# A change to a kernel

A Trainium2 kernel in raw Bass. Each change is traced through the code before it is run; then its result is given, and at the end why.

## The inputs

From the reference program:

~~~python
D_MODEL = 1024
BATCH = 1
SEQ = 512
DEPTH = 2
BLOCK = 128
A_WIDTH = D_MODEL // 2
A_HEAD_DIM = 64
A_HEADS = A_WIDTH // A_HEAD_DIM
A_KV_HEADS = A_HEADS // 4
WINDOW = 128
B_WIDTH = D_MODEL - A_WIDTH
SSM_GROUP = 16
SSM_GROUPS = B_WIDTH // SSM_GROUP
SSM_STATE = 64
DT_MIN = 0.001
DT_MAX = 0.1
C_WIDTH = D_MODEL
C_HEADS = A_HEADS
C_HEAD_DIM = C_WIDTH // C_HEADS
C_KV_HEADS = C_HEADS // 4
IDX_HEADS = 8
IDX_DIM = 64
TOPK_MAX = 256
NUM_BUCKETS = 32
REL_MAX_DIST = 1024
EPS = 1e-6
NEG_INF = -1e30
EVEN_SPLITS = (A_WIDTH, A_KV_HEADS * A_HEAD_DIM, A_KV_HEADS * A_HEAD_DIM, A_WIDTH, B_WIDTH, B_WIDTH)
ODD_SPLITS = (C_WIDTH, C_KV_HEADS * C_HEAD_DIM, C_KV_HEADS * C_HEAD_DIM, C_WIDTH,
              IDX_HEADS * IDX_DIM, IDX_DIM, IDX_HEADS)
N_EVEN = (DEPTH + 1) // 2
N_ODD = DEPTH // 2
HEAD_DIM = 64
N_HEADS_TOTAL = D_MODEL // HEAD_DIM
N_MEM_HEADS = 4
N_MIX_HEADS = N_HEADS_TOTAL - N_MEM_HEADS
D_MIX = N_MIX_HEADS * HEAD_DIM
MEM_TOKENS = 256
D_FF = 2816
def setup_inputs(seed=0):
    out = dict(first_inputs(seed))
    for name, value in second_inputs(seed + 1).items():
        if name != "x":
            out[name + "_2"] = value
    return out
def setup_inputs(seed=0):
    import zlib
    import numpy as np
    out = dict(_drawn_inputs(seed))
    spreads = {}
    factors = {'norm_g': 3.103,
     'ev_q_norm_g': 8.0,
     'ev_k_norm_g': 8.0,
     'ev_sinks': 4.864,
     'ev_ssm_log_dt': 3.827,
     'ev_ssm_a_re': 200.0,
     'ev_ssm_a_im': 3.757,
     'ev_ssm_b_re': 4.757,
     'ev_ssm_b_im': 4.728,
     'ev_ssm_c_re': 4.676,
     'ev_ssm_c_im': 4.864,
     'ev_glu_b': 8.0,
     'od_q_norm_g': 8.0,
     'od_k_norm_g': 8.0,
     'norm_mem_2': 4.65,
     'conv_b_2': 18.815,
     'norm_ffn_2': 3.645,
     'b_forget_2': 54.024}
    for name, (base, spread) in spreads.items():
        noise = np.random.default_rng([zlib.crc32(name.encode()), seed]).standard_normal(out[name].shape)
        drawn = base * np.exp(spread * noise) if base else spread * noise
        out[name] = __import__('jax').numpy.asarray(drawn.astype(out[name].dtype))
    for name, factor in factors.items():
        out[name] = (out[name] * factor).astype(out[name].dtype)
    return out
~~~

## The kernel

This version passes the check below. Parts that the changes do not touch are left out, as marked.

~~~python
import math
from contextlib import ExitStack
import numpy as np
import concourse.bass as bass
from concourse import mybir
F32 = mybir.dt.float32
F32R = mybir.dt.float32r
BF16 = mybir.dt.bfloat16
I32 = mybir.dt.int32
ALU = mybir.AluOpType
ACT = mybir.ActivationFunctionType
P = 128
S = 512
T = S // P
D = 1024
KD = D // P
EPS = 1e-6
NEG = -1e30
BIG = 3e38
MAGIC = 12582912.0
AH, AD, AKV = 8, 64, 2
CH, CD, CKV = 8, 128, 2
IH, ID = 8, 64
TOPK = 128
G, GH, GP = 32, 16, 64
ST = G * GP // P
FH, FD = 12, 64
# ... lines 28 to 32 left out
BX = 640
C_NORM_G, C_MIX, C_MEM, C_FFN, C_GLU, C_SKIP, C_EQ, C_EK, C_OQ, C_OK = 0, 16, 32, 48, 64, 72, 76, 77, 78, 79
C_CONV = 80
C_COLS = C_CONV + 2 * 176
RAW, SPLIT, SLOT, PIECE = 2, 3, 2048, 512
# ... lines 38 to 50 left out
class Weights:
    def __init__(self, ctx, nc):
        self.slots = []
        self.raw = ctx.enter_context(nc.sbuf_tensor("w_raw", [P, RAW, SLOT], F32))
        self.hi = ctx.enter_context(nc.sbuf_tensor("w_hi", [P, SPLIT, SLOT], F32R))
        self.lo = ctx.enter_context(nc.sbuf_tensor("w_lo", [P, SPLIT, SLOT], F32R))
        self.loaded = [ctx.enter_context(nc.semaphore(f"w_loaded{i}")) for i in range(RAW)]
        self.hi_done = ctx.enter_context(nc.semaphore("w_hi_done"))
        self.split_done = ctx.enter_context(nc.semaphore("w_split_done"))
        self.used = ctx.enter_context(nc.semaphore("w_used"))
# ... lines 61 to 64 left out
    def add(self, kk, nn, pieces):
        self.slots.append((kk, nn, pieces))
        r = (len(self.slots) - 1) % RAW
        self.arrived[r] += 16 * len(pieces)
        self.need.append(self.arrived[r])
    def load(self, sp, until):
        for n in range(self.sent, min(len(self.slots), until + RAW + SPLIT)):
            kk, nn, pieces = self.slots[n]
            if n >= RAW:
                sp.wait_ge(self.split_done, n - RAW + 1)
            dst = self.raw[:, n % RAW, 0:kk * nn].rearrange("p (k n) -> p k n", k=kk)
            for c, src in pieces:
                sp.dma_start(dst[:, :, c:c + src.shape[2]], src).then_inc(self.loaded[n % RAW], 16)
            self.sent = n + 1
    def split(self, pool, until):
        for n in range(self.cut, min(len(self.slots), until + SPLIT)):
# ... lines 81 to 86 left out
            for c in range(0, size, PIECE):
                ins = pool.tensor_scalar(hi[:, c:min(c + PIECE, size)], raw[:, c:min(c + PIECE, size)], 1.0, 1.0, ALU.mult, ALU.mult)
            ins.then_inc(self.hi_done, 1)
            pool.wait_ge(self.hi_done, n + 1)
            for c in range(0, size, PIECE):
                ins = pool.tensor_tensor(lo[:, c:min(c + PIECE, size)], raw[:, c:min(c + PIECE, size)], hi[:, c:min(c + PIECE, size)].bitcast(F32), ALU.subtract)
# ... lines 93 to 98 left out
def block_kernel(nc, t, out):
    ctx = ExitStack()
    with ctx:
        sb = lambda name, shape, dt=F32: ctx.enter_context(nc.sbuf_tensor(name, shape, dt))
        sig = lambda name: Signal(ctx, nc, name)
        W = Weights(ctx, nc)
        def tiles(w, k0, kk):
            return w[k0 * P:(k0 + kk) * P, :].rearrange("(k p) n -> p k n", p=P)
        def wide(w, c0, width, kd=KD):
            first = len(W.slots)
            for c in range(c0, c0 + width, 256):
                n = min(256, c0 + width - c)
                W.add(kd, n, [(0, tiles(w, 0, kd)[:, :, c:c + n])])
            return first
        def deep(w, k_first, k_tiles):
            first = len(W.slots)
            for half in range(2):
                for k in range(k_first, k_first + k_tiles, 4):
                    kk = min(4, k_first + k_tiles - k)
                    W.add(kk, 512, [(0, tiles(w, k, kk)[:, :, half * 512:half * 512 + 512])])
            return first
        ev, od, fox, dil = t["ev_w_in"][0], t["od_w_in"][0], t["w_in_fox_2"][0], t["w_in_dil_2"][0]
        AW, CW, FW = AH * AD, CH * CD, FH * FD
# ... lines 122 to 130 stand in the diff
            W.add(4, 512, [(0, tiles(t["ev_glu_w"][0], 0, 4)[:, :, half * 512:half * 512 + 512])])
        w = deep(t["ev_w_out"][0], 0, KD)
        w_ev_out = [[w, w + 1], [w + 2, w + 3]]
        w_od_qi = [wide(od, 2 * CW + 512, 256), 0]
        w_od_ki = len(W.slots)
        ki0 = 2 * CW + 512 + IH * ID
        W.add(KD, ID + IH, [(0, tiles(od, 0, KD)[:, :, ki0:ki0 + ID + IH])])
# ... lines 138 to 150 left out
        HALF = FC // 2
# ... lines 152 to 184 left out
        eps_col = sb("eps_col", [P, 1])
# ... lines 186 to 188 left out
        ps = ctx.enter_context(nc.psum_tensor("ps", [P, 8, 512], F32))
# ... lines 190 to 199 left out
        sem = lambda name: ctx.enter_context(nc.semaphore(name))
# ... lines 201 to 226 left out
            def add(self, dve, half, tile):
                if tile < T - 1:
                    dve.wait_ge(self.summed.s, self.summed.at(3 * half + tile + 1))
                else:
                    dve.wait_ge(W.used, self.slots[half][-1] + 1)
                hv = h[:, tile, half * 512:half * 512 + 512]
                dve.tensor_tensor(hv, hv, ps[:, self.banks[half][tile], :], ALU.add).then_inc(self.added.s, 1)
# ... lines 234 to 249 left out
        class Seam:
# ... lines 251 to 254 left out
            def bank(self, k):
# ... lines 256 to 297 left out
            def scalar(self, act):
                link = linker(act, act_link)
                normed = self.normed
                def scaled(tile):
# ... lines 302 to 308 left out
                    act.activation(seam_stat[:, 1, tile:tile + 1], seam_stat[:, 0, tile:tile + 1], ACT.Sqrt, scale=1.0 / D,
                                   bias=eps_col[:, 0:1]).then_inc(self.rooted.s, 1)
                    act.wait_ge(self.inverted.s, self.inverted.at(tile + 1))
                    act.activation(normed[:, tile % 2, :], h[:, tile, :], ACT.Copy,
                                   scale=seam_stat[:, 2, tile:tile + 1]).then_inc(self.scaled.s, 1)
                def hi(half):
                    for k in range(4, KD):
                        act.wait_ge(self.turned.s, self.turned.at(4 * half + k // 2 + 1))
                        act.activation(self.x(x_hi, k, half), self.bank(k), ACT.Copy,
                                       scale=col[:, self.gain + k:self.gain + k + 1]).then_inc(self.hi_ready.s, 1)
# ... lines 319 to 338 left out
                def add(tile):
                    if self.out is not None:
                        self.out.add(dve, 1, tile)
# ... lines 342 to 360 left out
        class EvenLayer:
            Q = 4
            C = S // Q
            N = 4 * T
            def __init__(self):
                self.at = at_a
                place = at_a
                self.normed = place("a_normed", 30, [P, 2, D])
                self.q, self.k = place("a_q", 0, [P, 4, S]), place("a_k", 8, [P, 2, S])
# ... lines 370 to 376 stand in the diff
                self.tm = place("s_tm", 66, [P, 4, 4, 32])
                self.bb = place("s_bb", 68, [P, 2, S])
                self.wrk = place("s_turns", 72, [P, S])
# ... lines 380 to 385 stand in the diff
                self.cs = nc.alloc_sbuf_tensor_at("s_cs", [P, 2, 4, S], F32, offset=h_at)
                self.time = place("s_time", 74, [P, self.C])
                self.y_hi, self.y_lo = place("y_hi", 30, [P, 4, S], F32R), place("y_lo", 38, [P, 4, S], F32R)
                self.gb, self.val, self.gat = place("gate_b", 46, [P, 4, S]), place("glu_val", 54, [P, 4, S]), place("glu_gate", 22, [P, 4, S])
                self.window = place("window", 68, [P, AH, 2 * P])
                self.L, self.PT = place("a_L", 76, [P, 4, 2 * P]), place("a_PT", 80, [P, 2, 7 * P])
                self.stat = soft_stat
                self.bucket, self.rel = place("bucket", 0, [NB, BX]), place("rel", 2.5, [NB, AH])
                self.neg, self.brow = place("neg_rows", 2.75, [AH, 2, BX]), place("brow", 7.75, [AH, 2, BX])
                self.ident_in, self.cols_in, self.ssm_in, self.bc_in, self.rel_in, self.sink_in = (
                    sem("a_" + n) for n in ("ident_in", "cols_in", "ssm_in", "bc_in", "rel_in", "sink_in"))
                self.time_in, self.sum_in, self.eps_ready, self.zeroed, self.bias_made, self.brow_ready, self.rows_stored = (
                    sem("a_" + n) for n in ("time_in", "sum_in", "eps_ready", "zeroed", "bias_made", "brow_ready", "rows_stored"))
                self.window_in, self.h_in, self.sin_asked, self.sin_ready, self.b_ready, self.b_spread = (
                    sem("a_" + n) for n in ("window_in", "h_in", "sin_asked", "sin_ready", "b_ready", "b_spread"))
                self.c_ready, self.c_spread, self.turns_ready, self.table_ready, self.t_made, self.t_ready = (
                    sem("a_" + n) for n in ("c_ready", "c_spread", "turns_ready", "table_ready", "t_made", "t_ready"))
                self.v_made, self.v_first, self.v_free, self.X_ready, self.y_made, self.y_ready, self.gelu_done = (
                    sem("a_" + n) for n in ("v_made", "v_first", "v_free", "X_ready", "y_made", "y_ready", "gelu_done"))
                self.split_y, self.block_done, self.evacuated, self.squared, self.sq_summed, self.root_ready = (
                    sem("a_" + n) for n in ("split_y", "block_done", "evacuated", "squared", "sq_summed", "root_ready"))
                self.inv_ready, self.spread, self.spread_free, self.scored, self.logged, self.expd = (
# ... lines 408 to 428 stand in the diff
                        return self.att_hi[:, k, :], self.att_lo[:, k, :]
# ... lines 430 to 435 stand in the diff
                slot = self.units[m][0]
                return slot != "t" and all(u[0] != slot for u in self.units[m + 1:])
            def told(self, m):
                return sum(not self.ends(i) for i in range(4, m + 1))
            def sync(self, sp):
# ... lines 441 to 446 left out
                W.load(sp, -RAW - SPLIT + 2)
# ... lines 448 to 450 left out
                W.load(sp, w_ev_q)
                sp.wait_ge(self.rows_stored, 32)
# ... lines 453 to 459 stand in the diff
            def load_tables(self, act):
                for dst, src, arrival in ((self.rel[:, :], "rel_bias", self.rel_in), (self.bucket[:, :], "c_bucket", self.rel_in),
# ... lines 462 to 464 left out
            def load_more(self, sp):
                for dst, src, arrival in ((self.ub[:, 1, :, :], "l_b", self.bc_in), (self.uc[:, 1, :, :], "l_c", self.bc_in),
# ... lines 467 to 469 left out
            def gpsimd(self, pool):
                pool.memset(self.ca[:, :, :, :], 0.0)
                pool.memset(self.inv[:, :], 0.0)
                pool.memset(self.bb[:, :, :], 0.0).then_inc(self.zeroed, 1)
            def tensor(self, pe):
                def dense(m):
                    slot, j, bank = self.units[m]
                    before = [i for i in range(m) if self.units[i][2] == bank]
                    if before:
                        pe.wait_ge(self.evacuated, before[-1] + 1)
                    if slot == "t":
                        power, part = divmod(j, 2)
                        pe.wait_ge(self.b_spread, 2 * power + 2)
                        pad = self.bb if power == 0 else self.ca[:, power - 1, :, :]
                        for k in range(4):
                            mm = pe.transpose(ps[:, bank, k * P:(k + 1) * P], pad[:, part, k * P:(k + 1) * P], ident[:, :])
                        mm.then_inc(self.block_done, 1)
                        return
                    if j == 0:
                        pe.wait_ge(W.split_done, slot + 1)
                    hi, lo = W.parts(slot)
                    if slot == w_ev_v:
# ... lines 492 to 495 left out
                        mm.then_inc(W.used, 1)
                        return
                    self.dense_part(pe, m, 0, KD)
                def end_states(k):
                    pe.wait_ge(self.evacuated, self.unit("t", 7) + 1)
                    if k >= 1:
                        pe.wait_ge(self.v_free, k)
                    for first in range(2):
                        if first:
                            pe.wait_ge(self.v_first, k + 1)
                        for part in range(2):
                            for s in range(self.Q):
                                for b in (first, first + 2):
                                    r = slice(32 * b, 32 * b + 32)
                                    c0 = 256 * (b % 2) + P * part
                                    mm = pe.matmul(ps[:, 4 + b // 2, c0:c0 + P], self.bt[r, 3 - s, part, k * P:(k + 1) * P],
                                                   self.u[r, k, s * P:(s + 1) * P], start=s == 0, stop=s == 3)
                        mm.then_inc(self.v_made if first else self.v_first, 1)
# ... lines 514 to 522 left out
                def outputs(k):
# ... lines 524 to 533 left out
                    for s in range(self.Q):
                        for part in range(2):
                            for b in range(4):
                                c0 = 128 * k + 32 * b
                                mm = pe.matmul(ps[32 * b:32 * b + 32, 6, s * P + 1:(s + 1) * P], self.ca[:, s + 1, part, c0:c0 + 32],
                                               self.X[:, k % 2, part, b * P:b * P + P - 1], start=False, stop=s == 3 and part == 1,
                                               skip_group_check=True)
# ... lines 541 to 551 stand in the diff
                        row = ident[:, 2 * i + e:2 * i + e + 1].to_broadcast([P, 64])
                        mm = pe.matmul(ps[64 * e:64 * e + 64, 3 + 4 * (i % 2), :], row, self.inv[:, :], start=True, stop=True)
                    mm.then_inc(self.spread, 1)
# ... lines 555 to 560 left out
                for m in range(4, 8):
                    dense(m)
# ... lines 563 to 590 stand in the diff
                slot, j, bank = self.units[m]
                hi, lo = W.parts(slot)
                for k in range(k0, k1):
                    mm = product(pe, ps[:, bank, :], [v[:, k, j * P:(j + 1) * P] for v in (hi, lo)], [v[:, k, :] for v in xs],
                                 k == 0, k == KD - 1, False)
                if k1 == KD:
                    mm.then_inc(W.used if self.ends(m) else self.block_done, 1)
            def keys(self, qb):
                return max(qb - 1, 0), qb + 1
            def attend(self, pe):
                def scores(s):
# ... lines 602 to 609 stand in the diff
                        r = slice(64 * e, 64 * e + 64)
                        pe.matmul(ps[:, e, 0:(k1 - k0) * P], self.q[r, pair, qb * P:(qb + 1) * P], self.k[r, pair // 2, k0 * P:k1 * P],
                                  start=True, stop=True).then_inc(self.scored, 1)
                def turn(s):
# ... lines 614 to 617 left out
                    for e in range(2):
                        pe.wait_ge(self.scaled, 2 * s + e + 1)
# ... lines 620 to 623 left out
                def values(pair):
# ... lines 625 to 627 left out
                    kv = pair // 2
# ... lines 629 to 635 left out
                def gated(n):
                    half, i = divmod(n, 4)
                    slot = w_glu + half
                    if i == 0:
                        pe.wait_ge(W.split_done, slot + 1)
# ... lines 641 to 647 stand in the diff
                    for k in range(4):
                        mm = product(pe, ps[:, 7 - 2 * (n % 2), :], [w[:, k, i * P:(i + 1) * P] for w in (hi, lo)],
                                     [self.y_hi[:, k, :], self.y_lo[:, k, :]], k == 0, k == 3, False)
                    mm.then_inc(W.used if i == 3 else self.glu_summed, 1)
                out_ = self.out
                scores(0)
                for s in range(self.N):
# ... lines 655 to 675 stand in the diff
                values(3)
                pe.wait_ge(W.split_done, out_.slots[0][0] + 1)
# ... lines 678 to 693 left out
            def scalar(self, act):
                link = linker(act, act_link)
                def evacuate(m, dst, func=ACT.Copy):
                    slot, j, bank = self.units[m]
                    if m < 4:
                        act.wait_ge(W.used, slot + 1)
                    elif self.ends(m):
                        act.wait_ge(W.used, slot + 1)
                    else:
                        act.wait_ge(self.block_done, self.told(m))
                    act.activation(dst, ps[:, bank, :], func).then_inc(self.evacuated, 1)
                def square(i, x):
                    act.wait_ge(self.evacuated, self.q_unit(i) + 1)
                    if i >= 2:
                        act.wait_ge(self.sq_summed, i - 1)
                    act.activation(self.sq[:, i % 2, :], x, ACT.Square).then_inc(self.squared, 1)
                def tables(k):
# ... lines 711 to 713 left out
                    act.activation(self.cs[:, 0, k, :], self.cs[:, 0, k, :], ACT.Sin, scale=-6.283185,
                                   bias=pih_col[:, 0:1]).then_inc(self.table_ready, 1)
                def spread(dst, src, done):
                    for g in range(2):
                        r = slice(64 * g, 64 * g + 64)
                        act.activation(dst[r, :, :].rearrange("p a (j g h) -> p a j g h", g=2, h=GH)[:, :, :, g, :],
                                       src[r, :, :].rearrange("p a (j h) -> p a j h", h=GH), ACT.Copy).then_inc(done, 1)
                self.load_tables(act)
                act.wait_ge(self.eps_ready, 1)
# ... lines 723 to 777 stand in the diff
                    k0, k1 = self.keys(qb)
                    w = (k1 - k0) * P
                    for e in range(2):
                        hd = 2 * pair + e
                        x, y = self.stat[:, (2 * s + e) % 4, :], self.L[:, (2 * s + e) % 4, 0:w]
                        act.wait_ge(self.logged, 2 * s + e + 1)
                        act.activation(x[:, 3:4], neg_sink[:, hd:hd + 1], ACT.Exp, scale=-1.0, bias=x[:, 0:1])
                        act.activation(y, y, ACT.Exp, scale=-1.0, bias=x[:, 0:1], accum_out=x[:, 1:2]).then_inc(self.expd, 1)
                def copy(s):
                    pair, qb = self.steps[s]
                    k0, k1 = self.keys(qb)
                    n = k1 - k0
                    if pair >= 1 and qb == 0:
                        act.wait_ge(self.summed, 2 * pair)
                    act.wait_ge(self.turned, s + 1)
                    a = (k0 + qb) * P
                    act.activation(self.PT[:, :, a:a + n * P], ps[:, 2 + 2 * (s % 2), 0:2 * n * P].rearrange("p (e x) -> p e x", e=2),
                                   ACT.Copy).then_inc(self.copied, 1)
                def gate(m):
                    slot, j, bank = self.units[m]
                    if self.ends(m):
# ... lines 799 to 805 stand in the diff
                        act.wait_ge(W.used, w_glu + half + 1)
                    else:
                        act.wait_ge(self.glu_summed, 3 * half + i + 1)
                    dst = (self.val, self.gat)[half]
                    act.activation(dst[:, i, :], ps[:, 7 - 2 * (n % 2), :], ACT.Identity,
                                   bias=col[:, C_GLU + n:C_GLU + n + 1]).then_inc(self.glu_ready, 1)
                probs(0)
# ... lines 813 to 825 stand in the diff
                act.wait_ge(self.glu_ready, 8)
                for i in range(4):
                    act.activation(self.gat[:, i, :], self.gat[:, i, :], ACT.Sigmoid).then_inc(self.gates_ready, 1)
                for i in range(4):
                    act.activation(self.gb[:, i, :], self.gb[:, i, :], ACT.Silu).then_inc(self.gates_ready, 1)
            def vector(self, dve):
                link = linker(dve, dve_link)
                R, par = self.R, self.par
                dve.memset(eps_col[:, :], EPS).then_inc(self.eps_ready, 1)
# ... lines 835 to 837 left out
                for a, root in enumerate((CD ** 0.5, AD ** 0.5)):
                    dve.scalar_tensor_tensor(self.brow[:, a, 0:512], ps[0:AH, 6, :], root, self.neg[:, a, 0:512], ALU.mult, ALU.add)
                    ins = dve.scalar_tensor_tensor(self.brow[:, a, 512:BX], ps[0:AH, 7, 0:BX - 512], root, self.neg[:, a, 512:BX],
                                                   ALU.mult, ALU.add)
# ... lines 842 to 860 stand in the diff
                dt, a_re, a_im = (self.raw[:, i, :] for i in range(3))
                dve.wait_ge(self.ssm_in, 16)
# ... lines 863 to 906 left out
                a_ = (par[:, 4, :], par[:, 5, :])
# ... lines 908 to 930 left out
                def chunk_states(k):
# ... lines 932 to 947 left out
                    for src, dst in ((t0, t1), (t2, t0)):
                        for b in range(4):
                            j = 4 * k + b
                            ins = dve.tensor_tensor_scan(by_j(dst)[:, b, :], par[:, 6, j:j + 1].to_broadcast([P, self.C]), by_j(src)[:, b, :],
# ... lines 952 to 962 left out
                def skip(k):
                    dve.wait_ge(self.y_made, k + 1)
                    dve.scalar_tensor_tensor(self.u[:, k, :], self.u[:, k, :], col[:, C_SKIP + k:C_SKIP + k + 1], ps[:, 6, :],
                                             ALU.mult, ALU.add).then_inc(self.y_ready, 1)
                def head_scale(i):
# ... lines 968 to 970 left out
                    dve.scalar_tensor_tensor(x, x, col[:, gain:gain + 1], ps[:, 3 + 4 * (i % 2), :],
                                             ALU.mult, ALU.mult).then_inc(self.spread_free, 1)
                dve.wait_ge(self.c_spread, 10)
                chunk_states(0)
                dve.wait_ge(self.root_ready, 1)
                dve.reciprocal(self.inv[0:12, :], self.inv[0:12, :]).then_inc(self.inv_ready, 1)
                for i in range(6):
                    head_scale(i)
                chunk_states(1)
                skip(0)
# ... lines 981 to 986 stand in the diff
                link = linker(dve, dve_link)
                def logits(s):
                    pair, qb = self.steps[s]
                    k0, k1 = self.keys(qb)
                    w = (k1 - k0) * P
                    for e in range(2):
# ... lines 993 to 996 left out
                        dve.tensor_tensor_reduce(out=self.L[:, u, 0:w], in0=ps[:, e, 0:w], in1=self.window[:, hd, w - 1::-1],
                                                 scale=-AD ** -0.5, scalar=neg_sink[:, hd:hd + 1], op0=ALU.add, op1=ALU.min,
                                                 accum_out=self.stat[:, u, 0:1]).then_inc(self.logged, 1)
                def scaled(s):
# ... lines 1001 to 1016 stand in the diff
                    dve.tensor_tensor(self.att_lo[:, pair, :], g, self.att_hi[:, pair, :].bitcast(F32), ALU.subtract).then_inc(self.freed, 1)
# ... lines 1018 to 1029 left out
                logits(0)
                for s in range(self.N):
# ... lines 1032 to 1041 stand in the diff
                finish(3)
                for i in range(4):
                    dve.wait_ge(self.gates_ready, i + 1)
                    v = self.val[:, i, :]
                    link(dve.tensor_tensor(v, v, self.gat[:, i, :], ALU.mult))
                    dve.wait_ge(self.gates_ready, 5 + i)
                    link(dve.tensor_tensor(v, v, self.gb[:, i, :], ALU.mult))
                    link(dve.tensor_copy(x_hi[:, 4 + i, :], v))
                    dve.tensor_tensor(x_lo[:, 4 + i, :], v, x_hi[:, 4 + i, :].bitcast(F32), ALU.subtract).then_inc(self.joined, 1)
# ... lines 1051 to 1062 left out
        class OddLayer:
# ... lines 1064 to 1073 left out
            def __init__(self, seam, out_):
                place = at_a
# ... lines 1076 to 1099 left out
                rest = [(w_od_qi[1], 0), (w_od_qi[1], 1), (w_od_k, 0), (w_od_k, 1)] + [(w_od_q + i // 2, i % 2) for i in range(8)]
# ... lines 1101 to 1133 left out
            def tensor(self, pe):
                def dense(m, k0=0, k1=KD):
                    slot, j, bank = self.units[m]
                    if k0 == 0:
                        used = [i for i in range(m) if self.units[i][2] == bank]
# ... lines 1139 to 1165 left out
                def sq_sum(i):
                    pe.wait_ge(self.squared, i + 1)
                    if i == 0:
                        pe.wait_ge(self.wi_ready, 1)
                    c0 = 20 - i
                    pe.matmul(ps[0:10, 3, :], head_sum[:, 1, c0:c0 + 10], self.sq[:, i % 2, :], start=i == 0, stop=i == 9).then_inc(self.sq_summed, 1)
                def spread(i):
                    if i == 0:
                        pe.wait_ge(self.inv_ready, 1)
                        pe.wait_ge(self.seen_ready, 24)
                    if i >= 4:
                        pe.wait_ge(self.spread_free, i - 3)
                    pe.matmul(ps[:, 4 + i % 4, :], ident[:, i:i + 1].to_broadcast([P, P]), self.inv[:, :],
                              start=True, stop=True).then_inc(self.spread, 1)
# ... lines 1180 to 1207 left out
            def attend(self, pe):
# ... lines 1209 to 1229 left out
                def values(hd):
# ... lines 1231 to 1233 left out
                    kv = hd // 4
# ... lines 1235 to 1270 left out
            def scalar(self, act):
                def done(m):
                    slot, j, bank = self.units[m]
# ... lines 1274 to 1278 left out
                def evacuate(m, dst, func=ACT.Copy):
                    act.activation(dst, done(m), func).then_inc(self.evacuated, 1)
                def square(i):
                    act.wait_ge(self.evacuated, self.k_unit + i + 1)
                    if i >= 2:
                        act.wait_ge(self.sq_summed, i - 1)
                    act.activation(self.sq[:, i % 2, :], self.qk[:, i, :], ACT.Square).then_inc(self.squared, 1)
# ... lines 1286 to 1441 left out
        HALF = FC // 2
# ... lines 1443 to 1634 left out
            def dense(self, pe, m, k0, k1):
                slot, kind, j, bank, _ = self.blocks[m]
                if k0 == 0:
                    if j == 0:
                        pe.wait_ge(W.split_done, slot + 1)
                    before = [i for i in range(m) if self.blocks[i][3] == bank]
                    if before:
                        pe.wait_ge(self.evacuated.s, self.evacuated.at(before[-1] + 1))
                hi, lo = W.parts(slot)
                for k in range(k0, k1):
                    if kind == "tokens":
                        mm = product(pe, ps[:, bank, 0:256], [v[:, k, :] for v in (hi, lo)], [v[:, k, j * P:(j + 1) * P] for v in xs],
                                     k == 0, k == KD - 1, True)
                    else:
                        mm = product(pe, ps[:, bank, :], [v[:, k, j * P:(j + 1) * P] for v in (hi, lo)], [v[:, k, :] for v in xs],
                                     k == 0, k == KD - 1, False)
                if k1 == KD:
                    mm.then_inc(W.used if self.ends[m] else self.block_done.s, 1)
# ... lines 1653 to 1979 left out
            def load(self, sp):
                sp.wait_ge(self.gain_free.s, self.gain_free.at(2 * Mixer.N))
                src = t["norm_final_2"].rearrange("(a d) -> a d", a=1).to_broadcast([P, D])
                sp.dma_start(self.gain[:, :], src).then_inc(self.gain_in, 16)
# ... lines 1984 to 2111 left out
    inv = f(1) / (f(10000.0) ** (np.arange(0, 64, 2, dtype=f) / f(64)))
# ... lines 2113 to 2147 left out
~~~

## The check

Each version is built for the chip and then run in the instruction-level simulator with its race detector on. The run must end, and the outputs must be finite and agree with the reference within bounds. A version can fail by a data race, a semaphore race, a deadlock, NaN or inf, wrong values, a read of memory that it has not written, or a refusal by the build. The simulator fills memory that was never written with NaN and refuses most reads of bytes that still belong to an earlier tile. The race detector takes semaphore waits and drains, with what follows from them, as order. Queue order serves between TensorE's matmuls and transposes, except in the row-tile case below; on another engine it does not order a compute instruction's write after an earlier compute instruction's read, whatever the distance. It also counts as data races, when nothing orders them, two engines on one PSUM bank and 32-partition quadrant, reads included; two matmuls from different row tiles of one tiling mode into one bank and quadrant; and two Pool instructions in which different Q7 cores both read or both write the same 16 partitions, the cores being counted from each operand's start partition. A wait on an engine's compute instruction covers its earlier compute instructions. Most reads of SBUF or PSUM bytes last written under another tensor's name are refused, padding included.

## Change 1, to the kernel above

~~~diff
--- before.py
+++ after.py
@@ -122,9 +122,10 @@
         w_ev_u = wide(ev, AW + 256 + 512, 512)
         w_ev_q = wide(ev, 0, AW)
         w_ev_k = len(W.slots)
-        W.add(KD, 4 * AD, [(64 * i, tiles(ev, 0, KD)[:, :, AW + 64 * (i // 2):AW + 64 * (i // 2) + 64]) for i in range(4)])
+        W.add(KD, 2 * AD, [(0, tiles(ev, 0, KD)[:, :, AW:AW + 2 * AD])])
+        w_ev_ga = [wide(ev, AW + 256, 256), 0]
         w_ev_v = wide(ev, AW + 128, 128)
-        w_ev_ga = wide(ev, AW + 256, 512)
+        w_ev_ga[1] = wide(ev, AW + 512, 256)
         w_ev_gb = wide(ev, AW + 256 + 1024, 512)
         w_glu = len(W.slots)
         for half in range(2):
@@ -370,7 +371,7 @@
                 self.v = place("a_v", 12, [P, T, 2 * AD])
                 self.ga = place("a_gate", 14, [P, 4, S])
                 self.att_hi, self.att_lo = place("att_hi", 0, [P, 4, S], F32R), place("att_lo", 14, [P, 4, S], F32R)
-                self.sq, self.inv = place("a_squares", 14, [P, 2, S]), place("a_inverse", 18, [P, S])
+                self.sq, self.inv = place("a_squares", 42, [P, 2, S]), place("a_inverse", 18, [P, S])
                 self.u = place("a_u", 22, [P, 4, S])
                 self.bt = place("s_bt", 30, [P, 4, 2, S])
                 self.ca = place("s_ca", 46, [P, 5, 2, S])
@@ -380,6 +381,7 @@
                 self.ub, self.uc = place("s_ub", 76, [P, 2, 2, 256]), place("s_uc", 80, [P, 2, 2, 256])
                 self.cm = place("s_cmul", 84, [P, 2, 2, 256])
                 self.R, self.RI = place("s_R", 88, [P, 26, ST]), place("s_RI", 90, [P, ST], I32)
+                self.RP = ps[:, 3, 0:26 * ST].rearrange("p (i j) -> p i j", j=ST)
                 self.par, self.raw = place("s_par", 90.5, [P, 8, ST]), place("s_raw", 91.25, [P, 3, ST])
                 self.tmp = place("s_tmp", 76, [P, 3, S])
                 self.X = place("s_X", 82, [P, 2, 2, S])
@@ -408,21 +410,21 @@
                     sem("a_" + n) for n in ("inv_ready", "spread", "spread_free", "scored", "logged", "expd"))
                 self.scaled, self.turned, self.copied, self.summed, self.freed, self.glu_summed = (
                     sem("a_" + n) for n in ("scaled", "turned", "copied", "summed", "freed", "glu_summed"))
-                self.glu_ready, self.gates_ready, self.joined = (
-                    sem("a_" + n) for n in ("glu_ready", "gates_ready", "joined"))
+                self.glu_ready, self.gates_ready, self.joined, self.ga_ready = (
+                    sem("a_" + n) for n in ("glu_ready", "gates_ready", "joined", "ga_ready"))
                 self.x_in = [sem(f"a_x_in{i}") for i in range(T)]
                 self.first = Seam(None, C_NORM_G, (0, 1, 2, 3), self.normed, self.x_in)
                 b = []
                 for slot in range(2):
                     for j in range(2):
                         b.append((w_ev_u + slot, j, 4 + 2 * slot + j))
-                rest = [(w_ev_q, 0), (w_ev_q, 1), (w_ev_q + 1, 0), (w_ev_q + 1, 1), ("t", 0), ("t", 1), ("t", 2), ("t", 3), (w_ev_k, 0),
-                        ("t", 4), ("t", 5), ("t", 6), ("t", 7), (w_ev_k, 1), (w_ev_v, 0),
-                        (w_ev_ga, 0), (w_ev_ga, 1), (w_ev_ga + 1, 0), (w_ev_ga + 1, 1)]
+                rest = [(w_ev_q, 0), (w_ev_q, 1), (w_ev_q + 1, 0), (w_ev_q + 1, 1), (w_ev_k, 0), ("t", 0), ("t", 1), (w_ev_ga[0], 0),
+                        ("t", 2), ("t", 3), (w_ev_ga[0], 1), ("t", 4), ("t", 5), ("t", 6), ("t", 7), (w_ev_v, 0),
+                        (w_ev_ga[1], 0), (w_ev_ga[1], 1), (w_ev_gb, 0)]
                 for i, (slot, j) in enumerate(rest):
                     b.append((slot, j, i % 3))
-                for i in range(4):
-                    b.append((w_ev_gb + i // 2, i % 2, 7 - 2 * (i % 2)))
+                for i in range(1, 4):
+                    b.append((w_ev_gb + i // 2, i % 2, 7 if i % 2 else 5))
                 self.units = b
                 def operand(k):
                     if k < 4:
@@ -430,6 +432,8 @@
                     return x_hi[:, k, :], x_lo[:, k, :]
                 self.out = Out(w_ev_out, out_groups, operand, [(0, 1, 2, 3), (4, 5, 6, 7)])
                 self.steps = [(pair, qb) for pair in range(4) for qb in range(T)]
+                self.gate_fill = {0: (23, 0), 1: (23, 4), 2: (24, 0), 4: (24, 4), 5: (25, 0), 6: (25, 4)}
+                self.glu_fill = {9: 0, 12: 1, 14: 2, 17: 3, 20: 4, 22: 5, 25: 6, 28: 7}
             def unit(self, slot, j):
                 return [(u[0], u[1]) for u in self.units].index((slot, j))
             def ends(self, m):
@@ -453,7 +457,7 @@
                 sp.wait_ge(self.t_ready, 1)
                 sp.wait_ge(self.turns_ready, 4)
                 sp.dma_start(self.window[:, :, :], bass.AP(bias_rows, AH * BX + 1, [[1, P], [BX, AH], [1, 2 * P]])).then_inc(self.window_in, 16)
-                W.load(sp, w_ev_ga)
+                W.load(sp, w_ev_ga[1])
                 sp.wait_ge(self.X_ready, 4)
                 for i in range(T):
                     sp.dma_start(h[:, i, :], t["x"][0][i * P:(i + 1) * P, :]).then_inc(self.h_in, 16)
@@ -541,11 +545,15 @@
                     mm.then_inc(self.y_made, 1)
                 def sq_sum(i):
                     pe.wait_ge(self.squared, i + 1)
+                    if i == 0:
+                        pe.wait_ge(self.b_ready, 1)
                     c0 = 20 - 2 * i
                     pe.matmul(ps[0:12, 3, :], head_sum[:, 0, c0:c0 + 12], self.sq[:, i % 2, :], start=i == 0, stop=i == 5).then_inc(self.sq_summed, 1)
                 def spread(i):
                     if i == 0:
                         pe.wait_ge(self.inv_ready, 1)
+                    if i == 1:
+                        pe.wait_ge(self.t_ready, 1)
                     if i >= 2:
                         pe.wait_ge(self.spread_free, i - 1)
                     for e in range(2):
@@ -563,28 +571,29 @@
                 pe.wait_ge(self.sum_in, 16)
                 sq_sum(0)
                 sq_sum(1)
-                for m in range(8, 13):
-                    dense(m)
+                dense(8)
                 sq_sum(2)
                 sq_sum(3)
-                for m in range(13, 18):
+                for m in range(9, 12):
+                    dense(m)
+                sq_sum(4)
+                sq_sum(5)
+                for m in range(12, 19):
                     dense(m)
                 end_states(0)
-                sq_sum(4)
-                dense(18)
+                dense(19)
                 own_terms()
-                sq_sum(5)
-                dense(19)
                 end_states(1)
                 for i in range(6):
                     spread(i)
+                outputs(0)
                 dense(20)
-                outputs(0)
                 end_states(2)
+                outputs(1)
+                end_states(3)
                 dense(21)
-                outputs(1)
+                outputs(2)
                 dense(22)
-                end_states(3)
                 self.outputs = outputs
                 self.attend(pe)
             def dense_part(self, pe, m, k0, k1):
@@ -602,8 +611,8 @@
                     pair, qb = self.steps[s]
                     k0, k1 = self.keys(qb)
                     if s == 0:
-                        pe.wait_ge(self.spread_free, 6)
                         pe.wait_ge(self.evacuated, 23)
+                        pe.wait_ge(self.v_free, 4)
                     else:
                         pe.wait_ge(self.logged, 2 * s)
                     for e in range(2):
@@ -641,7 +650,7 @@
                     if n == 0:
                         pe.wait_ge(self.split_y, 4)
                     if n < 2:
-                        pe.wait_ge(self.evacuated, len(self.units) - 1 + n)
+                        pe.wait_ge(self.evacuated, len(self.units))
                     else:
                         pe.wait_ge(self.glu_ready, n - 1)
                     hi, lo = W.parts(slot)
@@ -655,21 +664,18 @@
                     pair, qb = self.steps[s]
                     if s + 1 < self.N:
                         scores(s + 1)
-                    if s < 8:
-                        m = 23 + s // 2
-                        if s % 2 == 0:
-                            slot, j, bank = self.units[m]
-                            if j == 0:
-                                pe.wait_ge(W.split_done, slot + 1)
-                            if m >= 25:
-                                pe.wait_ge(self.evacuated, m - 1)
-                            elif m == 24:
-                                pe.wait_ge(self.v_free, 4)
-                        self.dense_part(pe, m, 4 * (s % 2), 4 * (s % 2) + 4)
-                        if s in (0, 2):
-                            self.outputs(2 + s // 2)
-                    else:
-                        gated(s - 8)
+                    if s in self.gate_fill:
+                        m, k = self.gate_fill[s]
+                        slot, j, bank = self.units[m]
+                        if k == 0 and j == 0:
+                            pe.wait_ge(W.split_done, slot + 1)
+                        if m == 25 and k == 0:
+                            pe.wait_ge(self.evacuated, 24)
+                        self.dense_part(pe, m, k, k + 4)
+                    if s == 0:
+                        self.outputs(3)
+                    if s in self.glu_fill:
+                        gated(self.glu_fill[s])
                     if qb == 0 and pair > 0:
                         values(pair - 1)
                     turn(s)
@@ -723,55 +729,76 @@
                 self.first.preload(act)
                 act.wait_ge(self.cols_in, 16)
                 self.first.scalar(act)
-                act.wait_ge(self.sin_asked, 1)
-                act.activation(self.R[:, 12, :], self.R[:, 11, :], ACT.Sin, scale=6.283185)
-                act.activation(self.R[:, 13, :], self.R[:, 11, :], ACT.Sin, scale=3.1415925).then_inc(self.sin_ready, 1)
                 by_chunk = lambda x: x.rearrange("p (c s) -> p s c", s=self.Q)
                 for m in range(4):
                     slot, j, bank = self.units[m]
                     act.wait_ge(W.used, slot + 1)
                     act.activation(self.u[:, m, :].rearrange("p (s c) -> p s c", s=self.Q), by_chunk(ps[:, bank, :]),
                                    ACT.Copy).then_inc(self.evacuated, 1)
+                act.wait_ge(self.sin_asked, 1)
+                act.activation(self.R[:, 12, :], self.R[:, 11, :], ACT.Sin, scale=6.283185)
+                act.activation(self.R[:, 13, :], self.R[:, 11, :], ACT.Sin, scale=3.1415925).then_inc(self.sin_ready, 1)
                 def spread_b(m):
                     act.wait_ge(self.b_ready, m + 1)
                     spread(self.bb if m == 0 else self.ca[:, m - 1, :, :], self.ub[:, m % 2, :, :], self.b_spread)
+                def spread_c(d):
+                    act.wait_ge(self.c_ready, d + 1)
+                    spread(self.ca[:, d, :, :], self.uc[:, d % 2, :, :], self.c_spread)
+                def evacuate_t(j):
+                    evacuate(self.unit("t", j), self.bt[:, j // 2, j % 2, :])
                 act.wait_ge(self.rows_stored, 32)
-                for i in range(3):
+                for i in range(2):
                     evacuate(4 + i, self.q[:, i, :])
                     square(i, self.q[:, i, :])
+                evacuate(6, self.q[:, 2, :])
                 act.wait_ge(self.zeroed, 1)
                 spread_b(0)
                 spread_b(1)
                 evacuate(7, self.q[:, 3, :])
+                square(2, self.q[:, 2, :])
                 square(3, self.q[:, 3, :])
                 spread_b(2)
                 spread_b(3)
-                for i in range(4):
-                    evacuate(8 + i, self.bt[:, i // 2, i % 2, :])
+                slot, j, bank = self.units[8]
+                act.wait_ge(W.used, slot + 1)
+                for kv in range(2):
+                    for e in range(2):
+                        ins = act.activation(self.k[64 * e:64 * e + 64, kv, :], ps[64 * kv:64 * kv + 64, bank, :], ACT.Copy)
+                ins.then_inc(self.evacuated, 1)
+                for i in range(2):
+                    square(4 + i, self.k[:, i, :])
+                evacuate_t(0)
+                evacuate_t(1)
+                evacuate(11, self.ga[:, 0, :])
+                evacuate_t(2)
+                evacuate_t(3)
+                act.wait_ge(self.sq_summed, 6)
+                act.activation(self.inv[0:12, :], ps[0:12, 3, :], ACT.Sqrt, bias=eps_col[0:12, 0:1]).then_inc(self.root_ready, 1)
+                evacuate(14, self.ga[:, 1, :])
+                spread_c(0)
+                spread_c(1)
+                for j in range(4, 8):
+                    evacuate_t(j)
                 tables(0)
-                evacuate(12, self.k[:, 0, :])
-                square(4, self.k[:, 0, :])
-                for i in range(4, 8):
-                    evacuate(9 + i, self.bt[:, i // 2, i % 2, :])
+                spread_c(2)
+                spread_c(3)
                 tables(1)
-                evacuate(17, self.k[:, 1, :])
-                square(5, self.k[:, 1, :])
+                spread_c(4)
+                evacuate(19, self.v[:, :, :].rearrange("p t d -> p (t d)"))
+                act.wait_ge(self.t_made, 1)
+                act.activation(self.tm[:, :, :, :], ps[:, 7, :].rearrange("p (k d n) -> p k d n", k=4, d=4), ACT.Copy).then_inc(self.t_ready, 1)
                 tables(2)
                 tables(3)
-                evacuate(18, self.v[:, :, :].rearrange("p t d -> p (t d)"))
-                for d in range(5):
-                    act.wait_ge(self.c_ready, d + 1)
-                    spread(self.ca[:, d, :, :], self.uc[:, d % 2, :, :], self.c_spread)
-                act.wait_ge(self.t_made, 1)
-                act.activation(self.tm[:, :, :, :], ps[:, 7, :].rearrange("p (k d n) -> p k d n", k=4, d=4), ACT.Copy).then_inc(self.t_ready, 1)
-                act.wait_ge(self.sq_summed, 6)
-                act.activation(self.inv[0:12, :], ps[0:12, 3, :], ACT.Sqrt, bias=eps_col[0:12, 0:1]).then_inc(self.root_ready, 1)
                 act.wait_ge(self.spread, 6)
+                evacuate(20, self.ga[:, 2, :])
+                evacuate(21, self.ga[:, 3, :])
                 for i in range(4):
-                    evacuate(19 + i, self.ga[:, i, :], ACT.Silu)
+                    act.wait_ge(self.evacuated, (12, 15, 21, 22)[i])
+                    act.activation(self.ga[:, i, :], self.ga[:, i, :], ACT.Silu).then_inc(self.ga_ready, 1)
+                evacuate(22, self.gb[:, 0, :])
                 self.soft(act)
             def q_unit(self, i):
-                return (4, 5, 6, 7, 12, 17)[i]
+                return (4, 5, 6, 7, 8, 8)[i]
             def soft(self, act):
                 def probs(s):
                     pair, qb = self.steps[s]
@@ -799,7 +826,7 @@
                         act.wait_ge(W.used, slot + 1)
                     else:
                         act.wait_ge(self.block_done, self.told(m))
-                    act.activation(self.gb[:, m - 23, :], ps[:, bank, :], ACT.Copy).then_inc(self.evacuated, 1)
+                    act.activation(self.gb[:, m - 22, :], ps[:, bank, :], ACT.Copy).then_inc(self.evacuated, 1)
                 def glu(n):
                     half, i = divmod(n, 4)
                     if i == 3:
@@ -813,13 +840,12 @@
                 for s in range(self.N):
                     if s + 1 < self.N:
                         probs(s + 1)
-                    if s < 8:
-                        if s % 2 == 1:
-                            gate(23 + s // 2)
-                    else:
-                        glu(s - 8)
+                    if s in self.gate_fill and self.gate_fill[s][1] == 4:
+                        gate(self.gate_fill[s][0])
+                    if s in self.glu_fill:
+                        glu(self.glu_fill[s])
                     copy(s)
-                    if s == 4:
+                    if s == 2:
                         act.wait_ge(self.y_ready, 4)
                         for k in range(4):
                             act.activation(self.u[:, k, :], self.u[:, k, :], ACT.Gelu_apprx_tanh).then_inc(self.gelu_done, 1)
@@ -842,19 +868,21 @@
                 ins.then_inc(self.brow_ready, 1)
                 tt = lambda o, a, x, op: link(dve.tensor_tensor(o, a, x, op))
                 ts = lambda o, a, s1, s2, op0, op1: link(dve.tensor_scalar(o, a, s1, s2, op0, op1))
-                r = lambda i: R[:, i, :]
+                in_psum = (2, 4, 5, 7, 8, 10, 15, 18, 19, 21, 23)
+                r = lambda i: (self.RP if i in in_psum else R)[:, i, :]
                 def exp_parts(z, power, frac, tmp):
+                    n = r(23)
                     ts(tmp, z, -87.0, 88.0, ALU.max, ALU.min)
-                    ts(power, tmp, 1.0 / math.log(2), MAGIC, ALU.mult, ALU.add)
-                    ts(power, power, -MAGIC, None, ALU.add, ALU.bypass)
-                    link(dve.scalar_tensor_tensor(tmp, power, -0.693359375, tmp, ALU.mult, ALU.add))
-                    link(dve.scalar_tensor_tensor(tmp, power, 2.12194440e-4, tmp, ALU.mult, ALU.add))
+                    ts(n, tmp, 1.0 / math.log(2), MAGIC, ALU.mult, ALU.add)
+                    ts(n, n, -MAGIC, None, ALU.add, ALU.bypass)
+                    link(dve.scalar_tensor_tensor(tmp, n, -0.693359375, tmp, ALU.mult, ALU.add))
+                    link(dve.scalar_tensor_tensor(tmp, n, 2.12194440e-4, tmp, ALU.mult, ALU.add))
                     ts(frac, tmp, 1.0 / 9, 1.0, ALU.mult, ALU.add)
                     for k in range(8, 1, -1):
                         tt(frac, frac, tmp, ALU.mult)
                         ts(frac, frac, 1.0 / k, 1.0, ALU.mult, ALU.add)
                     tt(frac, frac, tmp, ALU.mult)
-                    ts(self.RI[:, :], power, 127.0, None, ALU.add, ALU.bypass)
+                    ts(self.RI[:, :], n, 127.0, None, ALU.add, ALU.bypass)
                     ts(self.RI[:, :], self.RI[:, :], 23, None, ALU.logical_shift_left, ALU.bypass)
                     link(dve.tensor_copy(power, self.RI[:, :].bitcast(F32)))
                 self.first.vector(dve)
@@ -981,6 +1009,7 @@
                 chunk_states(2)
                 skip(1)
                 chunk_states(3)
+                skip(2)
                 self.skip = skip
                 self.weigh(dve)
             def weigh(self, dve):
@@ -1001,16 +1030,16 @@
                     pair, qb = self.steps[s]
                     k0, k1 = self.keys(qb)
                     w = (k1 - k0) * P
+                    u = 2 * s % 4
+                    x = self.stat[:, u:u + 2, :]
+                    dve.wait_ge(self.expd, 2 * s + 2)
+                    link(dve.tensor_tensor(x[:, :, 1:2], x[:, :, 1:2], x[:, :, 3:4], ALU.add))
+                    link(dve.reciprocal(x[:, :, 2:3], x[:, :, 1:2]))
                     for e in range(2):
-                        u = (2 * s + e) % 4
-                        x = self.stat[:, u, :]
-                        dve.wait_ge(self.expd, 2 * s + e + 1)
-                        link(dve.tensor_tensor(x[:, 1:2], x[:, 1:2], x[:, 3:4], ALU.add))
-                        link(dve.reciprocal(x[:, 2:3], x[:, 1:2]))
-                        dve.tensor_scalar(self.L[:, u, 0:w], self.L[:, u, 0:w], x[:, 2:3], None, ALU.mult).then_inc(self.scaled, 1)
+                        dve.tensor_scalar(self.L[:, u + e, 0:w], self.L[:, u + e, 0:w], x[:, e, 2:3], None, ALU.mult).then_inc(self.scaled, 1)
                 def finish(pair):
                     dve.wait_ge(self.summed, 2 * (pair + 1))
-                    dve.wait_ge(self.evacuated, 20 + pair)
+                    dve.wait_ge(self.ga_ready, pair + 1)
                     g = self.ga[:, pair, :]
                     link(dve.tensor_tensor(g, ps[:, 3, :], g, ALU.mult))
                     link(dve.tensor_copy(self.att_hi[:, pair, :], g))
@@ -1032,10 +1061,10 @@
                     scaled(s)
                     if s + 1 < self.N:
                         logits(s + 1)
-                    if s in (1, 3):
-                        self.skip(2 + s // 2)
-                    if 5 <= s < 8:
-                        for i in range(3 * (s - 5), min(3 * (s - 5) + 3, 8)):
+                    if s == 1:
+                        self.skip(3)
+                    if 4 <= s < 7:
+                        for i in range(3 * (s - 4), min(3 * (s - 4) + 3, 8)):
                             y_split(i // 2, i % 2)
                     if s % T == 1 and s > T:
                         finish(s // T - 1)
~~~

### Trace

1. The diff, hunk by hunk.
- Slots: the k weights shrink to one 128-column slot, and the ga weights split around v.
- `a_squares` moves from 14 to 42 KiB. `RP` is a new view of PSUM bank 3, 26*16 = 416 columns.
- New semaphore `ga_ready`. Units are reordered to 26. `gate_fill` and `glu_fill` appear.
- SP loads up to `w_ev_ga[1]`.
- PE: sq_sum waits `b_ready`, spread(1) waits `t_ready`, and dense, end_states and outputs are reordered. scores(0) waits `v_free` 4 instead of `spread_free` 6. gated(n<2) waits `evacuated` 26. The fills move.
- ACT: Sin goes after the u evacuation. `spread_c` is interleaved, k is copied across partitions, and ga is evacuated raw with Silu later.
- DVE: some R rows go to PSUM, exp_parts uses row 23, skips move, and `scaled` is batched.

2. Slots. u is 0-1, q 2-3, k 4, ga[0] 5, v 6, ga[1] 7, gb 8-9, glu 10-11. Units are 4-7 q, 8 k, 9-10 t0-t1, 11 ga, 12-13 t2-t3, 14 ga, 15-18 t4-t7, 19 v, 20-21 ga, 22-25 gb. `W.used` rises with the slots: k at 8 gives 5, ga[0] at 14 gives 6, v at 19 gives 7, ga[1] at 21 gives 8. Order matches.

3. Does SP starve PE? `W.load(sp, w_ev_q)` sends n < 2+5 = 7, slots 0-6, before the `t_ready` wait. `t_ready` comes after `evacuate(19)`, which needs slot 6. It is loaded. Slot 7 is first used at dense(20), and spread(1) has already waited for `t_ready`. No cycle.

4. Banks of units 4-22 are i%3. Unit 8 is bank 1, freed by 5; 9 is bank 2 after 6; 15 is bank 2 after 12; 16 is bank 0 after 13; 17 is bank 1 after 14; 18 is bank 2 after 15. Each `dense` waits for `before[-1] + 1`. ACT evacuates 4,5,6,7,8,9,...,22 in unit order, so the counts hold. Unit 25 on bank 7 waits 24, which is unit 23. gated(0) and gated(1) wait 26, the last unit.

5. `sq` at 42-46 KiB lies over `bt[:, 3]` (bt is 30-46). `bt[:, 3]` is written by evacuate_t(6) and evacuate_t(7). ACT passes `act.wait_ge(self.sq_summed, 6)` first, so PE has finished reading the squares. The new ga rows 0 and 1 (14-18) no longer meet sq. `inv` (18-20) is ga row 2, written only after `spread` 6. Closed.

6. Squares and sums. square(2) waits `sq_summed` 1; sq_sum(0) waits `b_ready` 1, which needs Sin, which needs the u evacuation. PE has issued dense 4-7 by then. square(4) waits 3 and square(5) waits 4, and sq_sum(2) and (3) stand before dense(9). No deadlock. The k copy moves PSUM rows 64*kv to SBUF rows 64*e, and its last instruction increments `evacuated`, covering the earlier three.

7. The tables of B and C share `ca`. `spread_b(m)` writes `self.bb if m == 0 else self.ca[:, m - 1, :, :]`: m=1 gives ca[0], m=2 ca[1], m=3 ca[2]. A "t" unit reads `pad = self.bb if power == 0 else self.ca[:, power - 1, :, :]` with `power, part = divmod(j, 2)`: t2 and t3 read ca[0], t4 and t5 ca[1], t6 and t7 ca[2]. `spread_c(d)` writes `self.ca[:, d, :, :]`.

8. ACT order now: evacuate_t(2), evacuate_t(3), wait `sq_summed` 6, Sqrt, `evacuate(14, ...)`, `spread_c(0)`, `spread_c(1)`, then `for j in range(4, 8): evacuate_t(j)`. Is spread_c(0) after the readers of ca[0]? evacuate_t(3) waited `block_done` for unit 13, and that wait covers PE's earlier t2. Closed.

9. Is spread_c(1) after the readers of ca[1]? These are the eight transposes of units 15 and 16. PE issues them after dense(14). The last PE event ACT has seen is unit 14: ends(14) is true, so it waits `W.used` 6, incremented by unit 14's final matmul. That covers PE instructions up to unit 14 only. Units 15 and 16 signal `block_done`, and ACT waits for those in evacuate_t(4) and (5), after spread_c(1).

10. Can `c_ready` close it? `act.wait_ge(self.c_ready, 2)` takes a count whose producer is in left-out lines, meant to say that `uc[:, 1]` is filled. A wait there for the evacuation of units 15 or 16 would deadlock, since ACT makes those after spread_c(1). Nothing printed gives DVE a wait on `block_done` of those units. The old ACT order ran every C spread after unit 18, so no such wait was needed. In the reverse direction PE's dense(15) waits only `b_spread` 6 and `evacuated` 13, and dense(16) `b_spread` 6 and `evacuated` 14, none after `spread_c(1)`. Neither side is ordered.

11. So a write of ca[:, 1] by ACT and PE's reads of it for t4 and t5 are unordered. On a typical schedule PE passes the short transposes before ACT ends evacuate(14) and spread_c(0), so values may be right; the detector goes by waits. spread_c(2) and (3) come after evacuate_t(7), so ca[2] is safe.

12. Remaining places. scores(0) drops `spread_free` 6; `v_free` 4 comes from chunk_states(3) on DVE, after all six head_scale calls, and covers them. Silu waits `evacuated` 12, 15, 21, 22, matching units 11, 14, 20, 21; `finish` waits `ga_ready`. Batched `scaled` waits `expd` 2s+2, both heads. skip(3) at s=1 precedes Gelu at s=2, which waits `y_ready` 4; outputs(3) stands at s=0.

13. `RP` in bank 3: the Trainium skill's PSUM page says a VectorE instruction may take at most one PSUM tensor input, and that a second reads as zeros. The pairings are in left-out lines, as is the last RP read relative to `b_ready` 1. exp_parts itself mixes n with SBUF tmp, at most one from PSUM unless z or tmp is a PSUM row and meets n. Undecided.

14. Forecast: the firmest fault is step 9, present on every schedule because no wait connects the two accesses. The race detector should report ACT's write of `ca[:, 1]` against the transposes of t4 and t5. A fault from PSUM pairs remains only a possibility.

Verdict before the run: it fails with a data race (chance of passing: 13 in 100).

### Result

The version failed with a data race.

~~~text
RaceCondition: Single-core race (core 0)
WRITE(s_ca_63) without proper synchronization with prior op READ(s_ca_63) which is PE instruction #417, but this WRITE is only synchronized with PE instructions through #416.
Prior Instruction I-2472 :  PE Matmult wait:S[a_b_spread]>=6 out=[dt.float32@ps_set+1024:[[4096, 128], [1, 128]]] in=[dt.float32@ident_set:[[128, 128], [1, 128]], dt.float32@s_ca_63_set+1024:[[5120, 128], [1, 128]]] start_tensor_calc=True stop_tensor_calc=True is_transpose=True tile_size=(128, 128) tile_position=(0, 0) 
Current Instruction I-12008 : ACT Activation wait:S[a_c_ready]>=2 out=[dt.float32@s_ca_63_set+1024:[[5120, 64], [32, 32], [1, 16]]] in=[dt.float32@s_uc_68_set+512:[[1024, 64], [1, 512]], 0, 1, 0] func=ActivationFunctionType.Copy  update:S[a_c_spread]++1
~~~

## Trying a fix

Step 9 found this. PE #417, waiting `a_b_spread` 6, transposes `s_ca_63` from element 1024, which is `ca[:, 1]`, for t4. ACT's write under `a_c_ready` 2 is `spread_c(1)`, ordered only through #416. The C write needs the completion of units 15 and 16, which `evacuate_t(5)` already waits for.

~~~diff
--- before.py
+++ after.py
@@ -777,6 +777,8 @@
                 evacuate(14, self.ga[:, 1, :])
                 spread_c(0)
+                for j in range(4, 6):
+                    evacuate_t(j)
                 spread_c(1)
-                for j in range(4, 8):
+                for j in range(6, 8):
                     evacuate_t(j)
                 tables(0)
~~~

`evacuate_t(5)` waits for unit 16, which covers all eight transposes of `ca[:, 1]` before `spread_c(1)`. Units 15 and 16 wait for no C spread, so the move adds no cycle; counts and space stay. The other spreads already follow their readers. The main risk is a hidden second fault. Chance of passing: 70 in 100.

The patched version deadlocked.

~~~text
DeadlockException: Deadlock detected!
simulate(): machine quiescent with 60 timeline(s) still parked — deadlock:
  core 0 I-12215: parked on SemWait { wait: SyncWait { sync_type: semaphore, id: 157, ant_name: Some("a_glu_ready"), wait_mode: sem_ge_imm, wait_value: Some(8), wait_reg: None }, receive_overhead_ns: 8 }
  core 0 I-12216: parked on DeviceAcquire { device: Engine { engine: Activation, component: WAIT_STAGE }, role: OTHER, parts: DeviceParts { mask: 65535, mode: 0 } }
  core 0 I-12217: parked on DeviceAcquire { device: Engine { engine: Activation, component: WAIT_STAGE }, role: OTHER, parts: DeviceParts { mask: 65535, mode: 0 } }
  core 0 I-12218: parked on DeviceAcquire { device: Engine { engine: Activation, component: WAIT_STAGE }, role: OTHER, parts: DeviceParts { mask: 65535, mode: 0 } }
[cut]
~~~

### A second try, on top of the first

The first fault is gone: the run now passes `spread_c(1)` and stops on one that the race hid. ACT is parked at `act.wait_ge(self.glu_ready, 8)`. `N = 4 * T` is 16, so the step loops run 0 to 15. The change's `self.glu_fill` has keys 9, 12, 14, 17, 20, 22, 25, 28; only the first three lie inside. PE issues `gated` and ACT `glu` three times, so `glu_ready` ends at 3 and the wait for 8 never passes. Trace step 1 names the table without comparing it with N. The message is cut. A repair of the table has to give n = 0 to 7 in order within steps below 16. The last `gate_fill` key is 6 and the last `y_split` is at s = 6; one filler each at steps 8 to 15 follows both.

~~~diff
--- before.py
+++ after.py
@@ -434,5 +434,5 @@
                 self.steps = [(pair, qb) for pair in range(4) for qb in range(T)]
                 self.gate_fill = {0: (23, 0), 1: (23, 4), 2: (24, 0), 4: (24, 4), 5: (25, 0), 6: (25, 4)}
-                self.glu_fill = {9: 0, 12: 1, 14: 2, 17: 3, 20: 4, 22: 5, 25: 6, 28: 7}
+                self.glu_fill = {8: 0, 9: 1, 10: 2, 11: 3, 12: 4, 13: 5, 14: 6, 15: 7}
             def unit(self, slot, j):
                 return [(u[0], u[1]) for u in self.units].index((slot, j))
~~~

PE and ACT read the same table, so eight products and eight evacuations run and `glu_ready` reaches 8, with `W.used` counted at n = 3 and 7. The former code used this spacing. `gated(0)` waits for `evacuated` 26, reached at step 6, and `split_y` 4, for which DVE needs from PE only work already issued. What follows the GLU has not run under this change. Chance of passing: 77 in 100.

The patched version passed the check.

The run confirms the two patches together: the race and the deadlock are both gone. The first patch was run alone and ended in the deadlock; the second was not run without the first, and the patched version was not run on a chip. The second try's claim about what `split_y` 4 needs rests on the body of `y_split`, which is left out; the run that passed shows that the wait is met. The last patch cures its fault, since all eight GLU fillers now run inside the step loops. It gives up the change's wider spacing for one filler a step from step 8. `spread_c(1)` loses its place before `evacuate_t(4)`.

## Why change 1 failed

The race turns on a rule from the check's text: a wait on an engine's compute instruction covers its earlier compute instructions, and waits and drains, with what follows from them, are what orders two engines. The first kernel ran all C spreads after `evacuate(18, ...)`, after every t unit.

The deadlock turns on another rule: a wait for at least a count passes only when the code that runs makes that many increments. A table looked up by loop step gives none for a key outside the loop, and raises no error. Before the change the index came from the step itself, in `gated(s - 8)` and `glu(s - 8)`, so the loop's length gave all of them.

The Trainium skill's architecture page calls unsynced concurrent access a real hazard. The failing version was not run on a chip, so whether its timing would meet the race is not known.

The trace in hindsight. The forecast of a data race was right, and step 9 decided it. Step 10 rested on the left-out producer of `c_ready`; the message settles that this wait gives no order with the transpose. The trace missed the second fault: step 1 lists `glu_fill` and step 12 checks the remaining places, but neither sets the keys against the 16 steps, which printed lines would have allowed. The verdict did not depend on it. Step 13's doubt over PSUM pairs in `RP` rested on left-out lines. The repair leaves that code alone and the patched version passes, so the check accepts it. The `v_free` increment in step 12 is left out as well.

To carry over. When a write is moved earlier on one engine, check for each reused buffer or table entry that it is ordered after another engine's last read of that same entry, not only of its neighbour. When work is placed by a table of steps, check that every key lies inside the loop, so that the final wait's count is reached.
